# A change to a kernel

A Trainium2 kernel in Tile. Each change is traced through the code before it is run; then its result is given, and at the end why.

## The inputs

From the reference program:

~~~python
D_MODEL = 1024
BATCH = 1
SEQ = 256
DEPTH = 1
DEC_BATCH = 1
DEC_SEQ = 256
PAST_LEN = 128
N_META = 16
SSM_HEADS = 16
SSM_HEAD_DIM = 64
D_SSM = SSM_HEADS * SSM_HEAD_DIM
SSM_GROUPS = 2
HEADS_PER_GROUP = SSM_HEADS // SSM_GROUPS
D_STATE = 128
D_CONV = 5
D_CONV_CH = D_SSM + 2 * SSM_GROUPS * D_STATE
CHUNK = 128
META_PAD = CHUNK - N_META
MLA_HEADS = 8
QK_NOPE_DIM = 64
QK_ROPE_DIM = 32
V_HEAD_DIM = 64
Q_LORA_RANK = 384
KV_LORA_RANK = 256
D_ATTN = MLA_HEADS * V_HEAD_DIM
ROPE_THETA = 10000.0
Q_BLOCK = 128
D_MIX = D_SSM + D_ATTN
SPLIT_Z = D_SSM
SPLIT_XBC = SPLIT_Z + D_CONV_CH
SPLIT_DT = SPLIT_XBC + 2 * SSM_HEADS
SPLIT_CQ = SPLIT_DT + Q_LORA_RANK
SPLIT_CKV = SPLIT_CQ + KV_LORA_RANK
D_IN_PROJ = SPLIT_CKV + QK_ROPE_DIM
PEER_HEADS = 8
N_KEYS = 128
N_EXPERTS = N_KEYS * N_KEYS
PEER_TOPK = 16
D_KEY = 256
D_SUBKEY = D_KEY // 2
PEER_BLOCK = 256
DEEPNORM_ALPHA = (2.0 * DEPTH) ** 0.25
DEEPNORM_BETA = (8.0 * DEPTH) ** -0.25
EPS = 1e-5
~~~

The reference program's inputs, by name, type and shape:

~~~text
x_prompt: float32 [1, 256, 1024]
x_sample: float32 [1, 256, 1024]
meta_tokens: float32 [16, 1024]
ln_in_g: float32 [1024]
ln_in_b: float32 [1024]
w_in: float32 [1, 1024, 3264]
conv_w: float32 [1, 5, 1536]
conv_b: float32 [1, 1536]
dt_bias_fwd: float32 [1, 16]
dt_bias_bwd: float32 [1, 16]
a_log_fwd: float32 [1, 16]
a_log_bwd: float32 [1, 16]
d_skip: float32 [1, 16]
ssm_norm_g: float32 [1, 1024]
q_norm_g: float32 [1, 384]
w_uq: float32 [1, 384, 768]
kv_norm_g: float32 [1, 256]
w_ukv: float32 [1, 256, 1024]
attn_norm_g: float32 [1, 512]
w_out: float32 [1, 1536, 1024]
ln1_g: float32 [1, 1024]
ln1_b: float32 [1, 1024]
peer_w_query: float32 [1, 1024, 2048]
peer_sub_keys: float32 [1, 2, 8, 128, 128]
peer_u: float32 [1, 16384, 1024]
peer_v: float32 [1, 16384, 1024]
ln2_g: float32 [1, 1024]
ln2_b: float32 [1, 1024]
~~~

## The kernel

This version passes the check below. Parts that the changes do not touch are left out, as marked.

~~~python
import itertools
import math
from contextlib import ExitStack
import concourse.bass as bass
import concourse.tile as tile
from concourse import mybir
F32 = mybir.dt.float32
F32R = mybir.dt.float32r
I32 = mybir.dt.int32
F16 = mybir.dt.float16
U32 = mybir.dt.uint32
AF = mybir.ActivationFunctionType
OP = mybir.AluOpType
AX = mybir.AxisListType
PSUM = bass.MemoryType.PSUM
D = 1024
NM = 16
L = 272
T = 256
HS = 16
HA = 8
KEYS = 128
TOPK = 16
EPS = 1e-5
ALPHA = 2.0 ** 0.25
NCAND = 80
BIG = -3.0e38
GT = 3
# ... lines 29 to 85 stand in the diff
    nc.vector.memset(eps, EPS)
    hd = [dram.tile([128, D], F32, name=f"hd{t}") for t in range(4)]
# ... lines 88 to 95 stand in the diff
        lo = p.tile([128, W], F32R, name=x + "lo", bufs=nb)
        nc.scalar.copy(hi[:, :n], raw[:, :n])
        lo_eng.tensor_tensor(lo[:, :n], raw[:, :n], hi[:, :n], op=OP.subtract)
        return hi[:, :n], lo[:, :n]
    def mm3(out, parts, n_done=0, n_all=None):
        n_all = n_all or 3 * len(parts)
        n = n_done
        for ah, al, bh, bl in parts:
# ... lines 104 to 127 stand in the diff
            nc.vector.scalar_tensor_tensor(dst[:P, cl], dst[:P, cl], rs[:P], b[:P, cl], op0=OP.mult, op1=OP.add)
    def transpose_split(pt, src, P, k0, dsts):
        for j in range(4):
            nc.tensor.transpose(pt[:, j, :P], src[:P, (k0 + j) * 128:(k0 + j + 1) * 128], ident[:P, :P])
        for hi, lo in dsts:
            nc.scalar.copy(hi, pt[:, :, :P])
            nc.vector.tensor_tensor(lo, pt[:, :, :P], hi, op=OP.subtract)
    def transpose_gain(pt, src, k0, dst, g):
        for j in range(4):
            nc.tensor.transpose(pt[:, j], src[:, (k0 + j) * 128:(k0 + j + 1) * 128], ident)
        nc.vector.tensor_tensor(dst, pt, g.to_broadcast([128, 4, 128]), op=OP.mult)
    def blk_tile(shape):
# ... lines 140 to 253 stand in the diff
                    nc.tensor.matmul(p2[:, 384:448], PT[:P, j], V[:P, j, h * 64:(h + 1) * 64],
# ... lines 255 to 272 stand in the diff
            mm3(pt, [(hi[:, k], lo[:, k], H[:, k], Lo[:, k]) for k in range(8)])
            if u < 12:
                cv = phw.tile([128, L], F32, name="cv")
                w = convp[:, u]
                nc.scalar.activation(cv, pt, AF.Identity, bias=w[:, 5:6], scale=w[:, 2:3])
                for j in (0, 1, 3, 4):
                    a, b = max(0, 2 - j), L - max(0, j - 2)
                    nc.vector.scalar_tensor_tensor(cv[:, a:b], pt[:, a + j - 2:b + j - 2], w[:, j:j + 1],
                                                   cv[:, a:b], op0=OP.mult, op1=OP.add)
                th = phw.tile([128, L], F32, name="th", bufs=2)
                nc.scalar.activation(th, cv, AF.Tanh)
                nc.vector.scalar_tensor_tensor(xbc[s][:, u], th, 1.0, cv, op0=OP.add, op1=OP.mult)
# ... lines 285 to 298 stand in the diff
                pz = pm()[:, :256]
                mm3(pz, [(H[:, k, sl], Lo[:, k, sl], w[k // 4][0][:, k % 4], w[k // 4][1][:, k % 4])
                         for k in range(8)])
                th = phw.tile([128, L], F32, name="th", bufs=2)[:, :256]
# ... lines 303 to 307 left out
    def step(gen, n=1):
        for _ in range(n):
            if next(gen, None) is None:
                return False
        return True
    def mix(main, *others):
        acc = [0.0] * len(others)
        n = 0
        for _ in main:
            for q, (g, rate) in enumerate(others):
                acc[q] += rate
                while acc[q] >= 1.0:
                    acc[q] -= 1.0
                    step(g)
    sst = ExitStack()
    ss_p = []
    def ssd(s):
# ... lines 325 to 329 left out
        pt = sa()
        for j, (c0, P) in enumerate(TILES):
# ... lines 332 to 354 left out
        rows = sw.tile([128, 512], F32, name="A2", bufs=1)[:HS]
# ... lines 356 to 359 left out
        for j in (1, 2):
            for q, m in enumerate((TI, TE, notTI, notTE)):
                c0 = ((j - 1) * 4 + q) * 32
# ... lines 363 to 378 left out
        yg = [sd.tile([128, D], F32, name=f"y{j}") for j in range(2)]
        ss = small.tile([128, 2, 2], F32, name="ss")
        for g in range(2):
            Bt, Ct = X[:, 8 + g], X[:, 10 + g]
            raw, mf, mb = [], {}, {}
            for j, (c0, P) in enumerate(TILES):
# ... lines 385 to 389 left out
                if j:
                    dcol = slice((j - 1) * 128, j * 128)
                    mf[j] = sw.tile([128, 128], F32, name=f"mf{j}", bufs=1)
                    mb[j] = sw.tile([128, 128], F32, name=f"mb{j}", bufs=1)
# ... lines 394 to 396 left out
            for j, (c0, P) in enumerate(TILES):
# ... lines 398 to 400 left out
                xx = sw.tile([128, 512], F32, name=f"xt{j}", bufs=1)
                nc.scalar.copy(xx[:P], px[:P])
                xt.append(xx)
            hs = slice(g * 8, g * 8 + 8)
# ... lines 405 to 411 stand in the diff
            for j in (1, 2):
                dcol = slice((j - 1) * 128, j * 128)
                pd = sa()
                for q in range(2):
                    R = sw.tile([128, 4, 2, 128], F32, name="R", bufs=1)
                    nc.sync.dma_start(R, bass.AP(tensor=rd.tensor,
                                                 offset=rd.offset + (g * 8 + q * 4) * 512 + (j - 1) * 128,
                                                 ap=[[0, 128], [256, 8], [1, 128]]))
                    A = sw.tile([128, 4, 128], F32, name="A")
                    A2 = quad(sw.tile([128, 512], F32, name="A2", bufs=1))
                    Dm = sw.tile([128, 4, 128], F32, name="Dm")
                    for hh in range(4):
# ... lines 424 to 437 stand in the diff
                    yield 1
                pf = sa()
                x0 = scaled(0, xw[:, j - 1])
                nc.tensor.matmul(pf, raw[0][:NM, dcol], x0[:NM], start=True, stop=(j == 1))
                if j == 2:
                    x1 = scaled(1, xw[:, 2])
                    nc.tensor.matmul(pf, raw[1][:, dcol], x1, start=False, stop=True)
# ... lines 445 to 457 stand in the diff
                    nc.tensor.matmul(pb2, raw[2][:, dcol], x2, start=True, stop=True)
                    t3 = sw.tile([128, 512], F32, name="t2")
                    nc.vector.tensor_tensor(t3.rearrange("p (h d) -> p h d", h=8),
# ... lines 461 to 485 stand in the diff
        for c in range(2):
            cl = slice(c * 512, (c + 1) * 512)
# ... lines 488 to 502 stand in the diff
                    nc.vector.scalar_tensor_tensor(h[t][:, cl], h[t][:, cl], ALPHA, acc[t], op0=OP.mult, op1=OP.add)
        for t in range(2):
            with tc.high_priority(offset=HP):
                layer_norm(h[t], h[t], 128, lq["g"], lq["b"])
                nc.sync.dma_start(x1d[2 * s + t], h[t])
                c0 = (2 * s + t) * 128
                for k0 in (0, 4):
                    transpose_split(quad(at()), h[t], 128, k0,
                                    [(x1T_hi[:, k0:k0 + 4, c0:c0 + 128], x1T_lo[:, k0:k0 + 4, c0:c0 + 128])])
            yield 1
    def queries(s):
# ... lines 514 to 520 stand in the diff
            sl = slice(s * T, (s + 1) * T)
            mm3(pq, [(hi[:, k], lo[:, k], x1T_hi[:, k, sl], x1T_lo[:, k, sl]) for k in range(8)])
            qs = rt2.tile([128, T], F32, name="qs")
            nc.scalar.copy(qs, pq)
            psc = quad(at())
            for t in range(2):
                nc.tensor.matmul(psc[:, t], qs[:, t * 128:(t + 1) * 128], key, start=True, stop=True)
            for t in range(2):
                S = psc[:, t]
                v, ix = tv[2 * s + t][:, hh], ti[2 * s + t][:, hh]
                nc.vector.max(v[:, 0:8], S)
                nc.vector.max_index(ix[:, 0:8], v[:, 0:8], S)
                S2 = rt2.tile([128, 128], F32, name="S2")
                nc.vector.match_replace(S2, v[:, 0:8], S, BIG)
                nc.vector.max(v[:, 8:16], S2)
                nc.vector.max_index(ix[:, 8:16], v[:, 8:16], S2)
            yield 1
    slots, bank = {}, {"f": sa}
    def route(t):
        V = nc.vector
        v = tv[t].rearrange("p (h a) k -> p h a k", a=2)
        cand = rp.tile([128, 8, NCAND], F32, name="cand")
        c0 = 0
        for a0, na, nb in ((0, 1, 16), (1, 1, 16), (2, 2, 8), (4, 4, 4), (8, 8, 2)):
# ... lines 545 to 563 left out
        V.tensor_reduce(sm, sh, axis=AX.X, op=OP.add)
# ... lines 565 to 575 left out
        V.tensor_single_scalar(grp, topp, 4, op=OP.logical_shift_right)
        V.tensor_single_scalar(r, topp, 15, op=OP.bitwise_and)
        V.tensor_scalar(x.bitcast(F32), grp, 1.0, -1.0, op0=OP.max, op1=OP.mult)
        V.tensor_scalar(x, x.bitcast(F32), 5.0, None, op0=OP.add)
        V.tensor_tensor(q, r, x, op=OP.logical_shift_right)
        V.tensor_tensor(x, q, x, op=OP.logical_shift_left)
        V.tensor_tensor(ab[:, 1], r, x, op=OP.subtract)
        nc.gpsimd.memset(q2, 1)
        V.tensor_tensor(x, q2, grp, op=OP.logical_shift_left)
        V.tensor_single_scalar(x, x, 1, op=OP.logical_shift_right)
# ... lines 586 to 590 left out
            eq = rp.tile([128, 8, 16, 16], F16, name="lq")
# ... lines 592 to 612 left out
    def gbuild(t):
        ijT, gl32 = slots[t]
        for b in range(8):
            stg = stgp.tile([128, 128, 16], F32, name="stg", bufs=2)
            for hb in range(2):
                c = b * 16 + hb * 8
                ohb = gb.tile([128, 128, 8], F16, name="ohb")
                oha = gb.tile([128, 128, 8], F16, name="oha")
                ohg = gb.tile([128, 128, 8], F16, name="ohg")
                it, jt, g0, g1 = (ijT[:, x, None, c:c + 8].to_broadcast([128, 128, 8]) for x in range(4))
# ... lines 623 to 633 stand in the diff
                        e = q4 * 4 + q
                        nc.tensor.matmul(pg[:, q], ohb[:, :, e], ohg[:, :, e], start=True, stop=False)
                        nc.tensor.matmul(pg[:, q], ohb[:, :, e], oha[:, :, e], start=False, stop=True)
                    e0 = hb * 8 + q4 * 4
                    nc.scalar.activation(stg[:, :, e0:e0 + 4], pg.rearrange("p q i -> p i q"), AF.Copy,
# ... lines 639 to 685 stand in the diff
    rp2 = rt.enter_context(pool("rp2", 2))
    eidx = gp.tile([128, 128], I32, name="eidx")
# ... lines 688 to 703 stand in the diff
    def gather(tab, n):
        r = dw[0].tile([128, D], F32, name="vraw", bufs=RAWS)
        nc.gpsimd.indirect_dma_start(out=r, out_offset=None, in_=tab,
                                     in_offset=bass.IndirectOffsetOnAxis(ap=eidx[:, n:n + 1], axis=0))
        return r
    def gathered():
# ... lines 710 to 716 left out
        for n in range(128):
            r = gather(i["v"], n)
            nc.vector.scalar_tensor_tensor(x1g, r, act[:, n:n + 1], x1g, op0=OP.mult, op1=OP.add)
            yield 1
# ... lines 721 to 726 stand in the diff
        lo = lo.rearrange("p (k m) -> p k m", k=8)
        pu = pu_bank()[:, :ND]
        mm3(pu, [(hi[:, k], lo[:, k], x1T_hi[:, k, :ND], x1T_lo[:, k, :ND]) for k in range(8)])
# ... lines 730 to 735 stand in the diff
            g = stgp.tile([128, ND // 16, 8, 16], F32, name="stg", bufs=2)
            nc.sync.dma_start(g.rearrange("p b i t -> p b (i t)"),
                              bass.AP(tensor=gd.tensor, offset=gd.offset + c * 16,
                                      ap=[[2048, 128], [128 * 2048, ND // 16], [1, 128]]))
            gblk[c // 8] = g
        hi, lo = stream(i["v"][c * 128:(c + 1) * 128], 1024, nc.vector, (dw[0], "v", RAWS, NL, 1024))
# ... lines 742 to 749 left out
        if c == 0:
            acc.extend(banks(n)() for n in range(2, 8))
        return wh, wl, hi, lo
    def outer(c, t, wh, wl, hi, lo):
        tl = slice(t * 128, (t + 1) * 128)
# ... lines 755 to 779 stand in the diff
    for t in range(3):
        nc.sync.dma_start(xs[:, t], x1d[t])
    for n, v in enumerate(("ln2_g", "ln2_b")):
        nc.scalar.dma_start(gb2[:, n], bcast_row(i[v], D))
# ... lines 784 to 796 left out
def layout(inp):
# ... lines 798 to 809 left out
    z, xb, dt, cq, ckv, kr = (w[:, s:e] for s, e in
# ... lines 811 to 823 left out
    r["w_uv"] = f(ukv[..., 64:].reshape(2, 128, 2, 256).transpose(2, 1, 0, 3).reshape(2, 128, 512))
    r["w_out"] = f(a["w_out"][0].reshape(6, 2, 128, 2, 512).transpose(3, 0, 2, 1, 4).reshape(2, 6, 128, 1024))
    r["w_q"] = f(a["peer_w_query"][0].reshape(8, 128, 16, 128).transpose(2, 1, 0, 3).reshape(16, 128, 1024))
    r["keysT"] = f(a["peer_sub_keys"][0].transpose(3, 1, 0, 2).reshape(128, 16, 128))
# ... lines 828 to 834 stand in the diff
    r["rope"] = f(np.concatenate([np.zeros((64, L), np.float32), c, c, -s, s], 0).astype(np.float32))
    return {k: f(v) for k, v in r.items()}
def kernel(**inputs):
    import numpy as np
# ... lines 839 to 850 left out
~~~

## The check

Each version is built for the chip and then run in the instruction-level simulator with its race detector on. The run must end, and the outputs must be finite and agree with the reference within bounds. A version can fail by a data race, a semaphore race, a deadlock, NaN or inf, wrong values, a read of memory that it has not written, or a refusal by the build. The simulator fills memory that was never written with NaN and refuses most reads of bytes that still belong to an earlier tile. Tile gives a tile its slot at its first write; tiles of one tag take their slots in the order in which the code first writes them, while other ready work may be reordered; a deadlock over slots is found when the kernel is built.

## Change 1, to the kernel above

~~~diff
--- before.py
+++ after.py
@@ -29,57 +29,82 @@
 ND = 384
 GSC = 2.0 ** 14
 LAG = 32
+GBB = 4
+RES = 2
+SPILL = 4
+UPR = 2
 RAWS = 4
 NL = 4
-CRATE = (1.0, 1.4)
+CRATE = 1.5
+NQ = 8
+RQ0 = 0
 TC = {"schedule_with_timeline_sim": True}
-GRATE = 2.3
+GRATE = 1.25
 HP = 400
-G_ACT = (1,)
-G_POOL = (0,)
+P3 = (0, 1, 2)
+BANKS = (((3, 4, 5, 6, 7), (), P3), ((3, 4, 5), (6, 7), P3), ((3, 4, 5), (6, 7), P3), ((3, 4, 5), (6, 7), P3))
+DEL = (3, 0)
+LO = {"w0": "pd", "z0": "p", "w1": "p", "z1": "p", "o0": "p", "o1": "p", "q0": "p", "q1": "p", "a0": "d", "a1": "d"}
+SSA, SSM, SSX, SSY, CN = "p", "p", "p", "p", "p"
+WBUF = ((3, 2), (3, 2))
+ARAW, AHI = 2, 1
+W0 = (12, 13, 14, 15, 16, 17, 8, 9, 10, 11, 0, 1, 2, 3, 4, 5, 6, 7)
+W1 = (12, 8, 9, 10, 11, 13, 14, 15, 16, 17, 0, 1, 2, 3, 4, 5, 6, 7)
+R0, R1 = 1.05, 1.05
+RS = 0.6
+RW, RQ = 0.25, 0.5
+PRE = 10
+GLO = {0: ("p", "a"), 1: ("p", "a"), 2: ("p", "a")}
 TILES = ((0, 16), (16, 128), (144, 128))
 def build(ctx, tc, i, o):
     nc = tc.nc
     const = ctx.enter_context(tc.tile_pool(name="const", bufs=1))
     small = ctx.enter_context(tc.tile_pool(name="small", bufs=2))
     dram = ctx.enter_context(tc.tile_pool(name="dram", bufs=1, space=bass.MemoryType.DRAM))
-    wst = ctx.enter_context(tc.tile_pool(name="wst", bufs=2))
     blk = ctx.enter_context(tc.tile_pool(name="blk", bufs=1))
     def pool(name, bufs, side="left", space=None):
         kw = {"space": space} if space is not None else {"side": side}
         return tc.tile_pool(name=name, bufs=bufs, reuse_waits="tile", **kw)
     def bcast_row(ap, n):
         return bass.AP(tensor=ap.tensor, offset=ap.offset, ap=[[0, 128], [1, n]])
-    def cload(name, shape, src):
+    def cload(name, shape, src, eng=None):
         t = const.tile(shape, F32, name=name)
-        nc.scalar.dma_start(t, src)
+        (eng or nc.sync).dma_start(t, src)
         return t
     ln = ExitStack()
     s1 = ExitStack()
+    wst = [s1.enter_context(pool("wst", 1, "right"))]
     ph = s1.enter_context(pool("ph", 1, "right"))
     phw = s1.enter_context(pool("phw", 3, "right"))
     pha = ln.enter_context(pool("pha", 1))
     lnp = ln.enter_context(pool("lnp", 2))
-    lning = lnp.tile([128, D], F32, name="lning", bufs=1)
-    nc.scalar.dma_start(lning, bcast_row(i["ln_in_g"], D))
-    lninb = lnp.tile([128, D], F32, name="lninb", bufs=1)
-    nc.scalar.dma_start(lninb, bcast_row(i["ln_in_b"], D))
-    mats = cload("mats", [128, 3, 128], i["mats"])
-    ident, TI, TE = mats[:, 0], mats[:, 1], mats[:, 2]
-    chans = cload("chans", [128, 89], i["chans"])
+    xin0 = []
+    lnc = {}
+    def ln_load(t):
+        x = lnp.tile([128, D], F32, name="xin")
+        nc.sync.dma_start(x, i[f"x{t // 2}"][(t % 2) * 128:(t % 2 + 1) * 128])
+        return x
+    xm = lnp.tile([128, 128], F32, name="xm", bufs=1)
+    nc.scalar.dma_start(xm, i["meta"].rearrange("t (s d) -> (t s) d", s=8))
+    mats = cload("mats", [128, 4, 128], i["mats"])
+    xin0.append(ln_load(0))
+    for n, v in (("g", "ln_in_g"), ("b", "ln_in_b")):
+        lnc["m" + n] = lnp.tile([128, 128], F32, name="m" + v, bufs=1)
+        nc.scalar.dma_start(lnc["m" + n], bass.AP(tensor=i[v].tensor, offset=i[v].offset,
+                                                  ap=[[0, 16], [128, 8], [1, 128]]))
+    for n, v in (("g", "ln_in_g"), ("b", "ln_in_b")):
+        lnc[n] = lnp.tile([128, D], F32, name=v, bufs=1)
+        nc.scalar.dma_start(lnc[n], bcast_row(i[v], D))
+        if n == "g":
+            xin0.append(ln_load(1))
+    chans = cload("chans", [128, 89], i["chans"], nc.gpsimd)
+    ident, TI, TE, seg8 = (mats[:, n] for n in range(4))
     chalf = chans[:, :72]
     nc.vector.tensor_scalar(chalf, chalf, 0.5, None, op0=OP.mult)
     convp = chalf.rearrange("p (u c) -> p u c", u=12)
     gq, gkv, gssm, gattn = chans[:, 72:75], chans[:, 75:77], chans[:, 77:85], chans[:, 85:89]
     rope = ph.tile([128, L], F32, name="rope")
-    nc.scalar.dma_start(rope, i["rope"])
-    dtb = cload("dtb", [128, 32], bcast_row(i["dt_bias"], 32))
-    aneg = cload("aneg", [128, 32], bcast_row(i["a_log"], 32))
-    dskip = cload("dskip", [128, HS], bcast_row(i["d_skip"], HS))
-    notTI = const.tile([128, 128], F32, name="notTI")
-    notTE = const.tile([128, 128], F32, name="notTE")
-    nc.gpsimd.tensor_scalar(notTI, TI, -1.0, 1.0, op0=OP.mult, op1=OP.add)
-    nc.gpsimd.tensor_scalar(notTE, TE, -1.0, 1.0, op0=OP.mult, op1=OP.add)
+    nc.gpsimd.dma_start(rope, i["rope"])
     ones = const.tile([128, 128], F32, name="ones")
     nc.vector.memset(ones, 1.0)
     eps = const.tile([128, 1], F32, name="eps")
@@ -88,8 +113,13 @@
     zd = [dram.tile([128, D], F32, name=f"zd{t}") for t in range(4)]
     x1d = [dram.tile([128, D], F32, name=f"x1d{t}") for t in range(4)]
     gd = dram.tile([ND // 16, 128, 2048], F32, name="gd")
+    turn = {}
+    def eng(phase, pattern=None):
+        pattern = pattern or LO[phase]
+        n = turn[phase] = turn.get(phase, -1) + 1
+        return {"d": nc.vector, "p": nc.gpsimd}[pattern[n % len(pattern)]]
     def stream(src, n, lo_eng, own=None):
-        p, x, nr, nb, W = own or (wst, "w", 2, 2, 1024)
+        p, x, nr, nb, W = own or (wst[-1], "w", *WBUF[len(wst) - 1], 1024)
         raw = p.tile([128, W], F32, name=x + "raw", bufs=nr)
         nc.sync.dma_start(raw[:, :n], src)
         hi = p.tile([128, W], F32R, name=x + "hi", bufs=nb)
@@ -104,24 +134,37 @@
             for a, b in ((ah, bh), (ah, bl), (al, bh)):
                 nc.tensor.matmul(out, a, b, start=(n == 0), stop=(n == n_all - 1))
                 n += 1
-    def rstd_of(out, ms, P, scale):
-        w = small.tile([128, 3], F32, name="nr")
-        v, t, y = w[:P, 0:1], w[:P, 1:2], w[:P, 2:3]
-        nc.vector.tensor_scalar(v, ms, scale, EPS, op0=OP.mult, op1=OP.add)
+    def newton(out, w, P, n):
+        v, t, y = (w[:P, q, :n] for q in range(3))
         nc.vector.tensor_single_scalar(t.bitcast(I32), v.bitcast(I32), 1, op=OP.logical_shift_right)
         nc.vector.tensor_scalar(y.bitcast(I32), t.bitcast(I32), -1.0, float(0x5F3759DF), op0=OP.mult, op1=OP.add)
         for it in range(3):
-            nc.vector.scalar_tensor_tensor(t, y, v, y, op0=OP.mult, op1=OP.mult)
+            if n == 1:
+                nc.vector.scalar_tensor_tensor(t, y, v, y, op0=OP.mult, op1=OP.mult)
+            else:
+                nc.vector.tensor_tensor(t, y, v, op=OP.mult)
+                nc.vector.tensor_tensor(t, t, y, op=OP.mult)
             nc.vector.tensor_scalar(t, t, -0.5, 1.5, op0=OP.mult, op1=OP.add)
             nc.vector.tensor_tensor(out if it == 2 else y, y, t, op=OP.mult)
-    def layer_norm(dst, x, P, g, b):
+    def rstd_of(out, ms, P, scale, n=1):
+        w = small.tile([128, 3, 2], F32, name="nr")
+        nc.vector.tensor_scalar(w[:P, 0, :n], ms, scale, EPS, op0=OP.mult, op1=OP.add)
+        newton(out, w, P, n)
+    def rstd_act(out, var, P):
+        nc.scalar.activation(out, var, AF.Sqrt, bias=eps[:P], scale=1.0)
+        nc.vector.reciprocal(out, out)
+    def layer_norm(dst, x, P, g, b, act=False):
         st = small.tile([128, 2, 6], F32, name="ln_st")
         mv = small.tile([128, 2], F32, name="ln_mv")
         rs = small.tile([128, 1], F32, name="ln_rs")
         for c in range(2):
             nc.vector.bn_stats(st[:P, c], x[:P, c * 512:(c + 1) * 512])
         nc.vector.bn_aggr(mv[:P], st[:P])
-        rstd_of(rs[:P], mv[:P, 1:2], P, 1.0)
+        if act:
+            rstd_act(rs[:P], mv[:P, 1:2], P)
+            lnc["rs"] = rs
+        else:
+            rstd_of(rs[:P], mv[:P, 1:2], P, 1.0)
         for c in range(2):
             cl = slice(c * 512, (c + 1) * 512)
             nc.vector.scalar_tensor_tensor(dst[:P, cl], x[:P, cl], mv[:P, 0:1], g[:P, cl], op0=OP.subtract, op1=OP.mult)
@@ -140,114 +183,131 @@
         return blk.tile(shape, F32, name="blk", bufs=4)
     xbc = [blk_tile([128, 12, L]) for _ in range(2)]
     yn = [blk_tile([128, 12, T]) for _ in range(2)]
-    misc = [const.tile([128, L], F32, name="misc0")]
+    misc = [ph.tile([128, L], F32, name="misc0")]
     pp = ctx.enter_context(pool("pp", 1, space=PSUM))
     def banks(*ns):
         it = itertools.cycle(ns)
         return lambda: pp.tile([128, 512], F32, name=f"bank{next(it)}")
-    pm, at, sa, pu_bank = banks(0, 1, 2), banks(3, 4, 5), banks(6, 7), banks(0, 1)
+    pu_bank = banks(0, 1)
+    sets = {}
+    def phase(n):
+        for k, b in enumerate(BANKS[n]):
+            sets[k] = banks(*b)
+    def pm():
+        return sets[2]()
+    def at():
+        return sets[0]()
+    def sa():
+        return sets[1]()
+    phase(0)
     def quad(p):
         return p.rearrange("p (a b) -> p a b", a=4)
     hT = [(q.tile([128, 8, L], F32R, name=f"hTh{s}"), q.tile([128, 8, L], F32R, name=f"hTl{s}"))
           for s, q in ((0, pha), (1, ph))]
     cqkv = {}
+    def ln_meta():
+        st = small.tile([128, 6], F32, name="lm_st")
+        mv = small.tile([128, 4], F32, name="lm_mv")
+        nc.vector.bn_stats(st, xm)
+        nc.vector.bn_aggr(mv[:, 0:2], st)
+        pt = at()
+        nc.tensor.matmul(pt[:, 0:1], seg8, mv[:, 0:1], start=True, stop=True)
+        nc.vector.tensor_copy(mv[:, 2:3], pt[:, 0:1])
+        nc.vector.tensor_tensor(mv[:, 3:4], mv[:, 0:1], mv[:, 2:3], op=OP.subtract)
+        nc.vector.scalar_tensor_tensor(mv[:, 1:2], mv[:, 3:4], mv[:, 3:4], mv[:, 1:2], op0=OP.mult, op1=OP.add)
+        nc.tensor.matmul(pt[:, 2:3], seg8, mv[:, 1:2], start=True, stop=True)
+        rs = small.tile([128, 1], F32, name="ln_rs")
+        rstd_act(rs, pt[:, 2:3], 128)
+        nc.vector.scalar_tensor_tensor(xm, xm, mv[:, 2:3], lnc["mg"], op0=OP.subtract, op1=OP.mult)
+        nc.vector.scalar_tensor_tensor(xm, xm, rs, lnc["mb"], op0=OP.mult, op1=OP.add)
+        pt = at()
+        nc.tensor.transpose(pt[:, :128], xm, ident)
+        for hi, lo in hT:
+            pv = pt[:, :128].rearrange("d (t s) -> d s t", s=8)
+            nc.scalar.copy(hi[:, :, :NM], pv)
+            nc.vector.tensor_tensor(lo[:, :, :NM], pv, hi[:, :, :NM], op=OP.subtract)
     def ln_in(ts):
+        if ts[0] == 0:
+            ln_meta()
+        x = {t: xin0[t] if t < 2 else ln_load(t) for t in ts}
         for t in ts:
-            P = NM if t < 0 else 128
-            x = lnp.tile([128, D], F32, name="xin")
-            nc.sync.dma_start(x[:P], i["meta"] if t < 0 else i[f"x{t // 2}"][(t % 2) * 128:(t % 2 + 1) * 128])
             h = lnp.tile([128, D], F32, name="hln")
-            layer_norm(h, x, P, lning, lninb)
-            if t >= 0:
-                nc.sync.dma_start(hd[t], h)
+            layer_norm(h, x[t], 128, lnc["g"], lnc["b"], t < 2)
+            nc.sync.dma_start(hd[t], h)
+            c0 = NM + (t % 2) * 128
             for k0 in (0, 4):
-                if t < 0:
-                    d = [(hT[s][0][:, k0:k0 + 4, :NM], hT[s][1][:, k0:k0 + 4, :NM]) for s in range(2)]
-                else:
-                    c0 = NM + (t % 2) * 128
-                    d = [(hT[t // 2][0][:, k0:k0 + 4, c0:c0 + 128], hT[t // 2][1][:, k0:k0 + 4, c0:c0 + 128])]
-                transpose_split(quad(at()), h, P, k0, d)
+                hi, lo = hT[t // 2]
+                transpose_split(quad(at()), h, 128, k0, [(hi[:, k0:k0 + 4, c0:c0 + 128], lo[:, k0:k0 + 4, c0:c0 + 128])])
             yield 1
     md = s1.enter_context(pool("md", 1, "right"))
     mw = s1.enter_context(pool("mw", 2, "right"))
-    def A_LO():
-        return nc.vector
+    KT = ((0, 96), (96, 96), (192, 80))
+    sc = 1.0 / math.sqrt(96.0)
     def mla(s):
-        C = cqkv[s]
-        cn_hi = md.tile([128, 5, L], F32R, name="cn_hi")
-        cn_lo = md.tile([128, 5, L], F32R, name="cn_lo")
-        rs = []
-        for a, b in ((0, 3), (3, 5)):
-            pst = pm()
-            for k in range(a, b):
-                sq = mw.tile([128, L], F32, name="sq", bufs=3)
-                nc.scalar.activation(sq, C[:, k], AF.Square)
-                nc.tensor.matmul(pst[:, :L], ones, sq, start=(k == a), stop=(k == b - 1))
-            r = mw.tile([128, L], F32, name="sq", bufs=3)
-            nc.scalar.activation(r, pst[:, :L], AF.Sqrt, bias=eps, scale=1.0 / (128 * (b - a)))
-            rs.append(r)
-        for a, b, g, r in ((0, 3, gq, rs[0]), (3, 5, gkv, rs[1])):
-            nc.vector.reciprocal(r, r)
-            for k in range(a, b):
-                nc.vector.scalar_tensor_tensor(C[:, k], C[:, k], g[:, k - a:k - a + 1], r, op0=OP.mult, op1=OP.mult)
-            nc.scalar.copy(cn_hi[:, a:b], C[:, a:b])
-            nc.gpsimd.tensor_tensor(cn_lo[:, a:b], C[:, a:b], cn_hi[:, a:b], op=OP.subtract)
-        yield 1
-        kT = md.tile([96, HA, L], F32, name="kT")
+        for _ in range(DEL[s]):
+            yield 1
+        cn_hi, cn_lo, rs = cqkv[s]
+        dg = mw.tile([96, 96], F32, name="dg", bufs=1)
+        pR = at()
+        for j, (c0, P) in enumerate(KT):
+            nc.vector.tensor_scalar(dg[:P, :P], ident[:P, :P], rs[:P, 2 + j:3 + j], None, op0=OP.mult)
+            nc.tensor.matmul(pR[:64, c0:c0 + P], ones[:P, :64], dg[:P, :P], start=True, stop=True)
+        Rk = mw.tile([64, L], F32, name="sq", bufs=1)
+        nc.scalar.copy(Rk, pR[:64, :L])
+        scr = small.tile([128, 2], F32, name="scr")
+        nc.vector.tensor_scalar(scr, rs[:, 0:2], sc, None, op0=OP.mult)
+        kT = md.tile([128, HA, L], F32, name="kT")
         V = md.tile([96, 3, 512], F32, name="V")
         kr = mw.tile([32, 3, L], F32, name="qr", bufs=1)
         nc.vector.tensor_tensor(kr[:, 0], misc[s][64:96], rope[64:96], op=OP.mult)
         nc.vector.tensor_tensor(kr[:, 1], misc[s][96:128], rope[96:128], op=OP.mult)
         nc.vector.tensor_tensor(kr[:, 2], kr[:, 0], kr[:, 1], op=OP.add)
         nc.vector.tensor_copy(kT[64:96], kr[:, 2, None, :].to_broadcast([32, HA, L]))
+        nc.scalar.copy(kT[96:128], kr[:, 2, None, :].to_broadcast([32, HA, L]))
         for h in range(HA):
             if h % 2 == 0:
-                khi, klo = stream(i["w_uk"][h // 2], 512, A_LO(), (mw, "a", 2, 1, 512))
+                khi, klo = stream(i["w_uk"][h // 2], 512, eng(f"a{s}"), (mw, "a", ARAW, AHI, 512))
                 khi = khi.rearrange("p (h k m) -> p h k m", h=2, k=2)
                 klo = klo.rearrange("p (h k m) -> p h k m", h=2, k=2)
             pk = pm()
             mm3(pk[:, :L], [(khi[:, h % 2, k], klo[:, h % 2, k], cn_hi[:, 3 + k], cn_lo[:, 3 + k]) for k in range(2)])
-            nc.scalar.copy(kT[0:64, h], pk[0:64, :L])
+            nc.vector.tensor_tensor(kT[0:64, h], pk[0:64, :L], Rk, op=OP.mult)
             if h == 3:
                 yield 1
         for n in range(2):
-            vhi, vlo = stream(i["w_uv"][n], 512, A_LO(), (mw, "a", 2, 1, 512))
+            vhi, vlo = stream(i["w_uv"][n], 512, eng(f"a{s}"), (mw, "a", ARAW, AHI, 512))
             vhi = vhi.rearrange("p (k m) -> p k m", k=2)
             vlo = vlo.rearrange("p (k m) -> p k m", k=2)
-            for j, (c0, P) in enumerate(((0, 96), (96, 96), (192, 80))):
+            for j, (c0, P) in enumerate(KT):
                 pv = pm()[:, :256]
                 mm3(pv[:P], [(cn_hi[:, 3 + k, c0:c0 + P], cn_lo[:, 3 + k, c0:c0 + P], vhi[:, k], vlo[:, k])
                              for k in range(2)])
-                nc.scalar.copy(V[:P, j, n * 256:(n + 1) * 256], pv[:P])
+                nc.scalar.activation(V[:P, j, n * 256:(n + 1) * 256], pv[:P], AF.Copy, scale=rs[:P, 2 + j:3 + j])
         yield 1
         ob = [mw.tile([128, 512], F32, name="ob") for _ in range(2)]
-        sc = 1.0 / math.sqrt(96.0)
         for h in range(HA):
-            qhi, qlo = stream(i["w_uq"][h], 384, A_LO(), (mw, "a", 2, 1, 512))
+            qhi, qlo = stream(i["w_uq"][h], 384, eng(f"a{s}"), (mw, "a", ARAW, AHI, 512))
             qhi = qhi.rearrange("p (k m) -> p k m", k=3)
             qlo = qlo.rearrange("p (k m) -> p k m", k=3)
             pq = pm()
             mm3(pq[:, :T], [(qhi[:, k], qlo[:, k], cn_hi[:, k, NM:], cn_lo[:, k, NM:]) for k in range(3)])
-            qT = mw.tile([96, T], F32, name="qT")
+            qT = mw.tile([128, T], F32, name="qT")
             nc.scalar.copy(qT[0:64], pq[0:64, :T])
-            qr = mw.tile([32, 3, L], F32, name="qr", bufs=1)[:, :2, :T]
-            nc.vector.tensor_tensor(qr[:, 0], pq[64:96, :T], rope[64:96, NM:], op=OP.mult)
-            nc.vector.tensor_tensor(qr[:, 1], pq[96:128, :T], rope[96:128, NM:], op=OP.mult)
-            nc.vector.tensor_tensor(qT[64:96], qr[:, 0], qr[:, 1], op=OP.add)
+            nc.vector.tensor_tensor(qT[64:128], pq[64:128, :T], rope[64:128, NM:], op=OP.mult)
             for t in range(2):
                 ps = at()
                 nc.tensor.matmul(ps[:, :L], qT[:, t * 128:(t + 1) * 128], kT[:, h], start=True, stop=True)
                 mx = small.tile([128, 2], F32, name="mx")
                 nc.vector.tensor_reduce(mx[:, 0:1], ps[:, :L], axis=AX.X, op=OP.max)
-                nc.vector.tensor_scalar(mx[:, 0:1], mx[:, 0:1], -sc, None, op0=OP.mult)
+                nc.vector.tensor_scalar(mx[:, 0:1], mx[:, 0:1], scr[:, t:t + 1], -1.0, op0=OP.mult, op1=OP.mult)
                 Pm = mw.tile([128, 288], F32, name="Pm")
                 nc.gpsimd.memset(Pm[:, L:], 0.0)
-                nc.scalar.activation(Pm[:, :L], ps[:, :L], AF.Exp, bias=mx[:, 0:1], scale=sc, accum_out=mx[:, 1:2])
+                nc.scalar.activation(Pm[:, :L], ps[:, :L], AF.Exp, bias=mx[:, 0:1], scale=scr[:, t:t + 1], accum_out=mx[:, 1:2])
                 p2 = at()
                 for j in range(3):
                     nc.tensor.transpose(p2[:96, j * 128:(j + 1) * 128], Pm[:, j * 96:(j + 1) * 96], ident)
                 PT = mw.tile([96, 3, 128], F32, name="PT")
-                nc.vector.tensor_copy(PT, p2[:96, :384].rearrange("p (a b) -> p a b", a=3))
+                nc.scalar.copy(PT, p2[:96, :384].rearrange("p (a b) -> p a b", a=3))
                 rv = small.tile([128, 1], F32, name="rv")
                 nc.vector.reciprocal(rv, mx[:, 1:2])
                 for j, P in enumerate((96, 96, 80)):
@@ -255,18 +315,19 @@
                                      start=(j == 0), stop=(j == 2))
                 nc.scalar.activation(ob[t][:, h * 64:(h + 1) * 64], p2[:, 384:448], AF.Copy, scale=rv)
                 yield 1
+        r = small.tile([128, 2], F32, name="mlr")
         for t in range(2):
-            jk = mw.tile([128, 512], F16, name="sq", bufs=3)
-            r = small.tile([128, 1], F32, name="mlr")
-            nc.scalar.activation(jk, ob[t], AF.Square, accum_out=r)
-            rstd_of(r, r, 128, 1.0 / 512)
-            nc.vector.tensor_scalar(ob[t], ob[t], r, None, op0=OP.mult)
+            jk = mw.tile([128, 512], F16, name="sq", bufs=1)
+            nc.scalar.activation(jk, ob[t], AF.Square, accum_out=r[:, t:t + 1])
+        rstd_of(r, r, 128, 1.0 / 512, 2)
+        for t in range(2):
+            nc.scalar.activation(ob[t], ob[t], AF.Copy, scale=r[:, t:t + 1])
             transpose_gain(quad(at()), ob[t], 0, yn[s][:, 8:12, t * 128:(t + 1) * 128], gattn[:, :, None])
         yield 1
     def win(s):
         H, Lo = hT[s]
-        for u in (12, 13, 14, 15, 16, 17, 8, 9, 10, 11, 0, 1, 2, 3, 4, 5, 6, 7):
-            hi, lo = stream(i["w_in"][u], 1024, nc.gpsimd)
+        for u in (W1 if s else W0):
+            hi, lo = stream(i["w_in"][u], 1024, eng(f"w{s}"))
             hi = hi.rearrange("p (k m) -> p k m", k=8)
             lo = lo.rearrange("p (k m) -> p k m", k=8)
             pt = pm()[:, :L]
@@ -285,14 +346,37 @@
             elif u == 12:
                 nc.scalar.copy(misc[s], pt)
             else:
-                if u == 13:
-                    cqkv[s] = ph.tile([128, 5, L], F32, name="cqkv")
-                nc.scalar.copy(cqkv[s][:, u - 13], pt)
+                k = u - 13
+                if k == 0:
+                    cqkv[s] = (ph.tile([128, 5, L], F32R, name="cn_hi"), ph.tile([128, 5, L], F32R, name="cn_lo"),
+                               small.tile([128, 5], F32, name="rs"))
+                    pms, sqs = at(), []
+                ch_, cl_, rs = cqkv[s]
+                g = (gq if k < 3 else gkv)[:, k % 3:k % 3 + 1]
+                nc.scalar.activation(ch_[:, k], pt, AF.Copy, scale=g)
+                nc.vector.scalar_tensor_tensor(cl_[:, k], pt, g, ch_[:, k], op0=OP.mult, op1=OP.subtract)
+                sq = phw.tile([128, L], F32, name="sq", bufs=3)
+                nc.scalar.activation(sq, pt, AF.Square)
+                sqs.append(sq)
+                if k in (2, 4):
+                    cols = [(NM + 128 * t, 128) for t in range(2)] if k == 2 else KT
+                    for j, (c0, P) in enumerate(cols):
+                        c = j + (0 if k == 2 else 2)
+                        for n, q in enumerate(sqs):
+                            nc.tensor.matmul(pms[:P, c:c + 1], q[:, c0:c0 + P], ones[:, 0:1],
+                                             start=(n == 0), stop=(n == len(sqs) - 1))
+                    sqs = []
+                if k == 4:
+                    w = small.tile([128, 3, 5], F32, name="nrq")
+                    nc.vector.memset(w[:, 0], 1.0)
+                    for c0, c1, P, m in ((0, 2, 128, 384), (2, 4, 96, 256), (4, 5, 80, 256)):
+                        nc.vector.tensor_scalar(w[:P, 0, c0:c1], pms[:P, c0:c1], 1.0 / m, EPS, op0=OP.mult, op1=OP.add)
+                    newton(rs, w, 128, 5)
             yield 1
         for c in range(4):
             w = []
             for kh in range(2):
-                hi, lo = stream(i["w_z"][2 * c + kh], 1024, nc.gpsimd)
+                hi, lo = stream(i["w_z"][2 * c + kh], 1024, eng(f"z{s}"))
                 w.append((hi.rearrange("p (k m) -> p k m", k=4), lo.rearrange("p (k m) -> p k m", k=4)))
             for t in range(2):
                 sl = slice(NM + t * 128, NM + (t + 1) * 128)
@@ -405,7 +489,7 @@
             def scaled(j, w):
                 P = TILES[j][1]
                 t = sw.tile([128, 512], F32, name="xs_s")
-                nc.gpsimd.tensor_tensor(t[:P].rearrange("p (h d) -> p h d", h=8),
+                eng("ssx", SSX).tensor_tensor(t[:P].rearrange("p (h d) -> p h d", h=8),
                                         xt[j][:P].rearrange("p (h d) -> p h d", h=8),
                                         w[:P, hs, None].to_broadcast([P, 8, 64]), op=OP.mult)
                 return t
@@ -424,14 +508,14 @@
                         h = g * 8 + q * 4 + hh
                         cf = cs[:, (j - 1) * 4, h:h + 1]
                         cb = cs[:, (j - 1) * 4 + 1, HS + h:HS + h + 1]
-                        nc.vector.tensor_scalar(A[:, hh], R[:, hh, 0], cf, 0.0, op0=OP.subtract, op1=OP.min)
+                        nc.scalar.activation(A[:, hh], R[:, hh, 0], AF.Relu, bias=cf, scale=-1.0)
                         nc.vector.tensor_scalar(A2[:, hh], R[:, hh, 1], cb, 0.0, op0=OP.subtract, op1=OP.max)
                         nc.scalar.activation(Dm[:, hh], mf[j], AF.Copy, scale=dt[:, j, h:h + 1])
                         nc.vector.scalar_tensor_tensor(Dm[:, hh], mb[j], dt[:, j, HS + h:HS + h + 1], Dm[:, hh],
                                                        op0=OP.mult, op1=OP.add)
-                    nc.gpsimd.tensor_tensor(A, A, A2, op=OP.subtract)
-                    nc.scalar.activation(A, A, AF.Exp)
-                    nc.gpsimd.tensor_tensor(A, A, Dm, op=OP.mult)
+                    eng("ssa", SSA).tensor_tensor(A, A, A2, op=OP.add)
+                    nc.scalar.activation(A, A, AF.Exp, scale=-1.0)
+                    eng("ssm", SSM).tensor_tensor(A, A, Dm, op=OP.mult)
                     for hh in range(4):
                         sl = slice((q * 4 + hh) * 64, (q * 4 + hh + 1) * 64)
                         nc.tensor.matmul(pd[:, sl], A[:, hh], xt[j][:, sl], start=True, stop=True)
@@ -445,13 +529,13 @@
                 y = yg[j - 1][:, g * 512:(g + 1) * 512]
                 yv = y.rearrange("p (h d) -> p h d", h=8)
                 t2 = sw.tile([128, 512], F32, name="t2")
-                nc.gpsimd.tensor_tensor(t2.rearrange("p (h d) -> p h d", h=8),
+                eng("ssx", SSX).tensor_tensor(t2.rearrange("p (h d) -> p h d", h=8),
                                         xt[j].rearrange("p (h d) -> p h d", h=8),
                                         dskip[:, hs, None].to_broadcast([128, 8, 64]), op=OP.mult)
                 nc.vector.tensor_tensor(yv, pf.rearrange("p (h d) -> p h d", h=8),
                                         ex[:, (j - 1) * 4, hs, None].to_broadcast([128, 8, 64]), op=OP.mult)
                 nc.vector.tensor_tensor(y, pd, y, op=OP.add)
-                nc.gpsimd.tensor_tensor(y, y, t2, op=OP.add)
+                eng("ssy", SSY).tensor_tensor(y, y, t2, op=OP.add)
                 if j == 1:
                     pb2 = sa()
                     x2 = scaled(2, xw[:, 3])
@@ -461,25 +545,34 @@
                                             pb2.rearrange("p (h d) -> p h d", h=8),
                                             ex[:, 3, HS + g * 8:HS + g * 8 + 8, None].to_broadcast([128, 8, 64]),
                                             op=OP.mult)
-                    nc.gpsimd.tensor_tensor(y, y, t3, op=OP.add)
+                    eng("ssy", SSY).tensor_tensor(y, y, t3, op=OP.add)
                 zt = sw.tile([128, 512], F32, name="t2")
                 nc.sync.dma_start(zt, zd[2 * s + j - 1][:, g * 512:(g + 1) * 512])
                 nc.vector.scalar_tensor_tensor(y, y, 0.5, zt, op0=OP.mult, op1=OP.mult)
                 jk = sw.tile([128, 512], F16, name="jk", bufs=1)
                 nc.scalar.activation(jk, y, AF.Square, accum_out=ss[:, j - 1, g:g + 1])
                 yield 1
-        for j in range(2):
-            r = small.tile([128, 1], F32, name="ssr")
-            nc.vector.tensor_tensor(r, ss[:, j, 0:1], ss[:, j, 1:2], op=OP.add)
-            rstd_of(r, r, 128, 1.0 / D)
-            nc.vector.tensor_scalar(yg[j], yg[j], r, None, op0=OP.mult)
-            for k0 in (0, 4):
-                transpose_gain(quad(sa()), yg[j], k0,
-                               yn[s][:, k0:k0 + 4, j * 128:(j + 1) * 128], gssm[:, k0:k0 + 4, None])
+        r = small.tile([128, 2], F32, name="ssr")
+        nc.vector.tensor_tensor(r, ss[:, :, 0], ss[:, :, 1], op=OP.add)
+        rstd_of(r, r, 128, 1.0 / D, 2)
+        for k0 in (0, 4):
+            for j in range(2):
+                ysl = yg[j][:, k0 * 128:(k0 + 4) * 128]
+                if j:
+                    nc.vector.tensor_scalar(ysl, ysl, r[:, j:j + 1], None, op0=OP.mult)
+                else:
+                    nc.scalar.activation(ysl, ysl, AF.Copy, scale=r[:, j:j + 1])
+                transpose_gain(quad(sa()), yg[j], k0, yn[s][:, k0:k0 + 4, j * 128:(j + 1) * 128], gssm[:, k0:k0 + 4, None])
         yield 1
     lq = {}
     def wout(s):
         lp = lq["lp"]
+        yh = blk.tile([128, 12, T], F32R, name="blk", bufs=4)
+        yl = lp.tile([128, 12, T], F32R, name="yl")
+        for k0 in (8, 0, 4):
+            kl = slice(k0, k0 + 4)
+            nc.scalar.copy(yh[:, kl], yn[s][:, kl])
+            nc.vector.tensor_tensor(yl[:, kl], yn[s][:, kl], yh[:, kl], op=OP.subtract)
         h = [lp.tile([128, D], F32, name="hres", bufs=2) for _ in range(2)]
         for t in range(2):
             nc.sync.dma_start(h[t], hd[2 * s + t])
@@ -488,15 +581,11 @@
             acc = [pm() for t in range(2)]
             for n, k in enumerate((8, 9, 10, 11, 0, 1, 2, 3, 4, 5, 6, 7)):
                 if n % 2 == 0:
-                    hi, lo = stream(i["w_out"][c, (k // 2)], 1024, nc.gpsimd if n % 4 or s else nc.vector)
-                yh = lp.tile([128, T], F32R, name="yh", bufs=2)
-                yl = lp.tile([128, T], F32R, name="yl", bufs=2)
-                nc.scalar.copy(yh, yn[s][:, k])
-                nc.vector.tensor_tensor(yl, yn[s][:, k], yh, op=OP.subtract)
+                    hi, lo = stream(i["w_out"][c, (k // 2)], 1024, eng(f"o{s}"))
                 kl = slice((k % 2) * 512, (k % 2 + 1) * 512)
                 for t in range(2):
                     tl = slice(t * 128, (t + 1) * 128)
-                    mm3(acc[t], [(yh[:, tl], yl[:, tl], hi[:, kl], lo[:, kl])], n_done=3 * n, n_all=36)
+                    mm3(acc[t], [(yh[:, k, tl], yl[:, k, tl], hi[:, kl], lo[:, kl])], n_done=3 * n, n_all=36)
                 yield 1
             with tc.high_priority(offset=HP):
                 for t in range(2):
@@ -514,7 +603,7 @@
         for hh in range(16):
             key = rt2.tile([128, 128], F32, name="key")
             nc.sync.dma_start(key, i["keysT"][:, hh])
-            hi, lo = stream(i["w_q"][hh], 1024, nc.gpsimd)
+            hi, lo = stream(i["w_q"][hh], 1024, eng(f"q{s}"))
             hi = hi.rearrange("p (k m) -> p k m", k=8)
             lo = lo.rearrange("p (k m) -> p k m", k=8)
             pq = pm()[:, :T]
@@ -623,11 +712,11 @@
                 nc.vector.tensor_tensor(ohb, iota8, jt, op=OP.is_equal)
                 nc.vector.tensor_tensor(oha, iota8, it, op=OP.is_equal)
                 nc.vector.tensor_tensor(ohg, oha, g0, op=OP.mult)
-                if hb in G_ACT:
+                if GLO[t][hb] == "a":
                     for e in range(8):
                         nc.scalar.activation(oha[:, :, e], oha[:, :, e], AF.Copy, scale=gl32[:, c + e:c + e + 1])
                 else:
-                    (nc.gpsimd if hb in G_POOL else nc.vector).tensor_tensor(oha, oha, g1, op=OP.mult)
+                    (nc.gpsimd if GLO[t][hb] == "p" else nc.vector).tensor_tensor(oha, oha, g1, op=OP.mult)
                 for q4 in range(2):
                     pg = quad(bank["f"]())
                     for q in range(4):
@@ -639,47 +728,64 @@
                                          scale=1.0 / GSC)
                 yield 1
             nc.scalar.dma_start(gd[t * 8 + b], stg.rearrange("p i t -> p (i t)"))
-    for _ in ln_in((-1, 0, 1)):
+    for _ in ln_in((0, 1)):
         pass
+    warm = small.tile([128, 1], F32, name="warm")
+    nc.scalar.activation(warm, lnc["rs"], AF.Exp)
     lnb = ln_in((2, 3))
     w0, a0 = win(0), None
     for n in range(6):
         step(w0)
         if n >= 4:
             step(lnb)
-    mix(w0, (mla0 := mla(0), 1.05))
+    mix(w0, (mla0 := mla(0), R0))
     step(mla0, 100)
     step(lnb, 10)
     ln.close()
+    phase(1)
     ss_p.extend((sst.enter_context(pool("sd", 1)), sst.enter_context(pool("sw", 2))))
     misc.append(ss_p[0].tile([128, L], F32, name="misc1"))
+    dtb, aneg, dskip = (ss_p[0].tile([128, n], F32, name=f"head{q}") for q, n in enumerate((32, 32, HS)))
+    for t, v, n in ((dtb, "dt_bias", 32), (aneg, "a_log", 32), (dskip, "d_skip", HS)):
+        nc.sync.dma_start(t, bcast_row(i[v], n))
+    notTI = ss_p[0].tile([128, 128], F32, name="notTI")
+    notTE = ss_p[0].tile([128, 128], F32, name="notTE")
+    nc.gpsimd.tensor_scalar(notTI, TI, -1.0, 1.0, op0=OP.mult, op1=OP.add)
+    nc.gpsimd.tensor_scalar(notTE, TE, -1.0, 1.0, op0=OP.mult, op1=OP.add)
     nc.scalar.activation(aneg, aneg, AF.Exp)
     nc.vector.tensor_scalar(aneg, aneg, -1.0, None, op0=OP.mult)
     w1, sd0 = win(1), ssd(0)
-    for n in range(6):
+    for n in range(PRE):
         step(w1)
         step(sd0)
-    mix(w1, (mla1 := mla(1), 1.05), (sd0, 0.6))
+    mix(w1, (mla1 := mla(1), R1), (sd0, RS))
     step(sd0, 100)
     step(mla1, 100)
     s1.close()
+    phase(2)
     xt_pool = ctx.enter_context(pool("x1Tp", 1, "right"))
     x1T_hi = xt_pool.tile([128, 8, 512], F32R, name="x1T_hi")
     x1T_lo = xt_pool.tile([128, 8, 512], F32R, name="x1T_lo")
+    wst.append(ctx.enter_context(pool("wst2", 1, "right")))
     rt = ExitStack()
     rt1 = rt.enter_context(pool("rt1", 1, "right"))
     rt2 = rt.enter_context(pool("rt2", 2, "right"))
     tv = [rt1.tile([128, 16, 16], F32, name=f"tv{t}") for t in range(4)]
     ti = [rt1.tile([128, 16, 16], U32, name=f"ti{t}") for t in range(4)]
-    lp = lq["lp"] = rt.enter_context(pool("lp", 1, "right"))
+    lps = ExitStack()
+    lp = lq["lp"] = lps.enter_context(pool("lp", 1, "right"))
     for n, v in (("g", "ln1_g"), ("b", "ln1_b")):
         lq[n] = lp.tile([128, D], F32, name=v)
         nc.scalar.dma_start(lq[n], bcast_row(i[v], D))
     sd1 = ssd(1)
-    mix(wout(0), (sd1, 0.25))
-    mix(queries(0), (sd1, 0.5))
+    mix(wout(0), (sd1, RW))
+    q0 = queries(0)
+    for _ in range(NQ):
+        step(q0)
+        step(sd1)
     step(sd1, 100)
     sst.close()
+    phase(3)
     gp = ctx.enter_context(pool("gp", 1))
     stgp = ctx.enter_context(pool("stgp", 1))
     rp = rt.enter_context(pool("rp", 1))
@@ -688,16 +794,21 @@
     ggate = gp.tile([128, 128], F32, name="ggate")
     iotaA = rp.tile([128, 16, 16], F16, name="iotaA")
     nc.gpsimd.iota(iotaA, pattern=[[1, 16], [0, 16]], base=0, channel_multiplier=0, allow_small_or_imprecise_dtypes=True)
-    gb = rt.enter_context(pool("gb", 2))
-    iota8 = gb.tile([128, 128, 8], F16, name="iota8", bufs=1)
-    nc.gpsimd.iota(iota8, pattern=[[1, 128], [0, 8]], base=0, channel_multiplier=0, allow_small_or_imprecise_dtypes=True)
     def chain(*parts):
         for f, t in parts:
             for _ in f(t):
                 yield 1
-    ch = chain((route, 0), (gbuild, 0), (route, 1), (gbuild, 1))
-    mix(wout(1), (ch, CRATE[0]))
-    mix(queries(1), (ch, CRATE[1]))
+    ch = chain((route, 0))
+    for _ in wout(1):
+        step(q0, RQ0)
+    for _ in q0:
+        step(ch)
+    lps.close()
+    gb = rt.enter_context(pool("gb", GBB, "right"))
+    iota8 = gb.tile([128, 128, 8], F16, name="iota8", bufs=1)
+    nc.gpsimd.iota(iota8, pattern=[[1, 128], [0, 8]], base=0, channel_multiplier=0, allow_small_or_imprecise_dtypes=True)
+    ch = itertools.chain(ch, chain((gbuild, 0), (route, 1), (gbuild, 1)))
+    mix(queries(1), (ch, CRATE))
     x1g = gp.tile([128, D], F32, name="x1g")
     nc.sync.dma_start(x1g, x1d[GT])
     act = gp.tile([128, 128], F32, name="act")
@@ -721,6 +832,10 @@
     gg = gathered()
     bank["f"] = banks(2, 3, 4, 5, 6, 7)
     hblk, gblk, dw = {}, {}, []
+    hdr = {g: dram.tile([128, 8 * ND], F32, name=f"hdr{g}") for g in range(RES, RES + SPILL)}
+    def reload(g):
+        hblk[g] = blk_tile([128, 8, ND])
+        nc.sync.dma_start(hblk[g].rearrange("p c t -> p (c t)"), hdr[g])
     def up(c):
         hi, lo = stream(i["uT"][c], 1024, nc.gpsimd)
         hi = hi.rearrange("p (k m) -> p k m", k=8)
@@ -730,6 +845,8 @@
         if c % 8 == 0:
             hblk[c // 8] = blk_tile([128, 8, ND])
         nc.scalar.activation(hblk[c // 8][:, c % 8], pu, AF.Gelu)
+        if c % 8 == 7 and c // 8 in hdr:
+            nc.sync.dma_start(hdr[c // 8], hblk[c // 8].rearrange("p c t -> p (c t)"))
     acc = []
     def down(c):
         if c % 8 == 0:
@@ -755,25 +872,36 @@
         for q in range(2):
             ql = slice(q * 512, (q + 1) * 512)
             mm3(acc[2 * t + q], [(wh[:, tl], wl[:, tl], hi[:, ql], lo[:, ql])], n_done=3 * c, n_all=384)
-    n, cu, gacc = 0, 0, 0.0
+    n, cu = 0, 0
     for _ in itertools.chain(ch, chain((route, 2), (gbuild, 2), (route, 3))):
         n += 1
-        if n % 2 == 0 and cu < LAG:
+        if n % UPR == 0 and cu < 8 * (RES + SPILL):
             up(cu)
             cu += 1
     rt.close()
     dw.append(ctx.enter_context(pool("dw", 2, "right")))
+    while cu < 8 * (RES + SPILL):
+        up(cu)
+        cu += 1
+    def pace(x):
+        pace.acc += x
+        while pace.acc >= 1.0:
+            pace.acc -= 1.0
+            step(gg)
+    pace.acc = 0.0
     for c in range(128 - NL):
+        if c % 8 == 0:
+            for g in (2, 3) if c == 0 else (c // 8 + 3,):
+                if g in hdr:
+                    reload(g)
         while cu < min(128, 8 * (c // 8 + 3) + c % 8 + 1):
             up(cu)
             cu += 1
+            pace(GRATE)
         ops = down(c)
         for t in range(3):
             outer(c, t, *ops)
-        gacc += GRATE
-        while gacc >= 1.0:
-            gacc -= 1.0
-            step(gg)
+        pace(GRATE)
     step(gg, 1000)
     xs = blk_tile([128, 3, D])
     gb2 = blk_tile([128, 2, D])
@@ -828,7 +956,8 @@
     r["u"], r["v"] = a["peer_u"][0], a["peer_v"][0]
     r["uT"] = r["u"].reshape(128, 128, 8, 128).transpose(0, 3, 2, 1).reshape(128, 128, 1024)
     u = np.arange(128)
-    r["mats"] = f(np.stack([np.eye(128), u[:, None] <= u[None], u[:, None] < u[None]], 1).astype(np.float32))
+    r["mats"] = f(np.stack([np.eye(128), u[:, None] <= u[None], u[:, None] < u[None],
+                           (u[:, None] // 8 == u[None] // 8) / 8.0], 1).astype(np.float32))
     inv = np.float32(10000.0) ** (-np.arange(16, dtype=np.float32) / np.float32(16))
     ang = np.arange(L, dtype=np.float32)[:, None] * inv[None]
     c, s = np.cos(ang).T, np.sin(ang).T
~~~

### Trace

1. Hunks in the diff's order.
 - Constants: NQ = 8, RQ0 = 0, RES = 2, SPILL = 4, bank sets per phase, and engine patterns `LO`.
 - Setup: `wst` becomes a list of right-side pools. `xm`, `xin0` and `lnc` are new, `mats` gains `seg8`, and `notTI`/`dtb` move to the `sd` pool.
 - `eng`, `newton`, `rstd_of` with n columns, and `rstd_act`.
 - `phase(n)` rebinds `at`, `sa` and `pm`.
 - `ln_meta` normalises the 16 meta rows as 128 rows of 128.
 - `mla`: the norm moves out to `Rk`, `scr` and the V scale. `kT`/`qT` grow to 128 partitions.
 - `win`: writes `cn_hi`, `cn_lo`, `rs` and `pms`.
 - `ssd`: Relu form, both rstds together.
 - `wout`: `yh` is a `blk` tile, `yl` whole.
 - `gbuild`: engine by `GLO`.
 - Driver: `q0` is split, `ch` starts earlier, `lps` closes early, `gb` goes right.
 - `up` spills to `hdr`, and `reload` brings groups back.
 - `mats` in `layout`.

2. `ln_meta`. Is the layout right? `xm` row t·8+s holds features s·128..s·128+127 of token t. `seg8` is block-diagonal at 1/8, so its products give the mean of each token's eight rows. The variance is the mean of (row variance + squared offset), formed by `mv[:, 3:4], mv[:, 3:4], mv[:, 1:2]`. The transpose is read through `"d (t s) -> d s t"`, which gives [128, 8, 16] and matches `hi[:, :, :NM]`. `eps` is set by its memset before this runs. Closed.

3. `win`: can `pms` lose its bank while open? In phase 0 `at` cycles 3,4,5,6,7. `ln_in((0, 1))` takes six tiles: 3,4,5,6,7,3. `pms` takes bank 4 at u=13, and the `lnb` step after u=16 takes 5 and 6. u=17 ends the group, and the next `lnb` step takes 7 and 3. Bank 4 is not asked for in between. For s=1, `W1` reaches u=17 at its tenth item, PRE = 10 steps run only `w1` and `sd0`, and `sd0` uses `sa` on 6 and 7. Each column's accumulation finishes before the next column's `start`, so the bits that `first_mm` clears over the bank (the Trainium skill's PSUM page) cost no sum.

4. `newton(rs, w, 128, 5)`: are all rows defined? `nc.vector.memset(w[:, 0], 1.0)` fills v, then columns 0:2 on 128 rows, 2:4 on 96 and 4 on 80 are replaced from exactly the rows that the matmuls wrote. Closed by the memset.

5. `mla`: is the score the same? `qT[64:128]` holds the cosine and sine products separately, while `kT[64:96]` and `kT[96:128]` both hold `kr[:, 2]`. The 128-row contraction therefore sums the two halves. The nope rows of k carry `Rk`, the rope rows stay unscaled, and q's rstd enters by `scr`. All 128 rows of both operands are written. `Rk` and `jk` share tag `sq` with one buffer; the last read of `Rk` is at h=7 of the key loop, well before `jk`.

6. `ssd`: Relu(cf − R) = −min(R − cf, 0). Adding `A2` and taking exp with scale −1 gives the old exponent. `r` is [128, 2] from `ss[:, :, 0]` and `ss[:, :, 1]`; column j scales `yg[j]`. Values unchanged.

7. `wout`: the fifth `blk` tile. Slots hold xbc0, xbc1, yn0, yn1. xbc0's last reader is `ssd(0)`, drained by `step(sd0, 100)` before `wout(0)`. `yh` needs 12·256·4 = 12288 bytes in a 13056-byte slot. For s=1, yh0 and yn0 are free after `wout(0)`. No cycle.

8. Spill. Before `rt.close()` and just after it, `up` covers c = 0..47, groups 0 to 5. Groups 2 to 5 go to `hdr`; 4 and 5 take the slots of 2 and 3 once their stores finish. At c=0, groups 2 and 3 are reloaded into the slots of 4 and 5. At c=8 group 4 takes group 0's slot, and at c=16 group 5 takes group 1's. At c=24 the limit is 8·6+0+1 = 49, so `up(48)` opens group 6 in group 2's slot. Four live at a time throughout.

9. Driver order for `q0`. Is `tv[0]` whole before `route(0)` reads it? `queries(0)` runs `for hh in range(16)` with one `yield 1` per head, and writes `v, ix = tv[2 * s + t][:, hh], ti[2 * s + t][:, hh]`. The loop `for _ in range(NQ)` steps it eight times: heads 0 to 7.

10. Next, `for _ in wout(1): step(q0, RQ0)` with RQ0 = 0 runs `range(0)`, so no head is added. Then `for _ in q0: step(ch)`. Its first trip traces head 8 and then calls `step(ch)`, where `ch = chain((route, 0))`. Heads 9 to 15 of `tv[0]` have not been traced.

11. What does that first step of `route(0)` reach? Its printed head is `v = tv[t].rearrange("p (h a) k -> p h a k", a=2)`, `cand` of [128, 8, NCAND], then the loop over `(0, 1, 16)` and so on. No yield stands before the loop. The loop's body is left out, so the exact operands are not visible, but `cand` has all eight route heads, and these are built from `tv` pairs 0..15. With heads 0..8 present, pairs (0,1) to (6,7) are complete; pair (8,9) lacks its second half, and pairs (10,11) to (14,15) are missing.

12. Could Tile put the reads behind the later writes? Its dependencies come from traced access history, so a read traced first becomes the earlier side: the write of head 9 waits for that read, not the reverse. In the old driver `mix(queries(0), ...)` ran to its end before any `route`, and that ordering has been removed. On a middle trip (head 12) `route(0)` is further along, still short of heads 13 to 15. On the last trip (head 15) it has long since formed `cand`.

13. What lies in those bytes? `rt1` is a right-side pool, opened after `s1.close()` released the right-side pools `wst`, `ph`, `phw`, `md` and `mw`. Each `tv` tile is 16·16·4 = 1024 bytes per partition, and only heads 0..8 have been written. The rest is either never written (NaN) or an earlier tile's bytes, which the simulator refuses.

14. Remaining places. `lps` sits above `rt2` on the right and closes before `gb` opens there, so the pool order holds. `GLO[t][hb]` covers t = 0..2, as `gbuild` is called. `acc` takes banks 2 to 7 only after the builds finish, and `pu_bank` stays on 0 and 1.

15. Weighing: the premature `route(0)` is fixed by trace order, hence present on every schedule, and precedes the expert phase. The forecast is a read of `tv[0]` heads not yet written. NaN reaching a result is the lesser alternative, should the simulator let the read through.

Verdict before the run: it reads memory that it has not written, or goes out of bounds (chance of passing: 6 in 100).

### Result

The version read memory that it had not written, or went out of bounds.

~~~text
RuntimeError: Attempt to read data for sbuf tensor tv0_4216 (id: 652) accessed memory that's potentially conflicting with
  - V_2845 (line 260, 
~~~

## Trying a fix

Steps 10 to 13 found it: `tv0_4216` is `tv[0]`, read by `route(0)` before all heads are written, and `V_2845` is the earlier `md` tile of `mla`; the message is cut there. `q0` must be exhausted before `ch` starts; later routes already follow their queries.

~~~diff
--- before.py
+++ after.py
@@ -802,6 +802,5 @@
     for _ in wout(1):
         step(q0, RQ0)
-    for _ in q0:
-        step(ch)
+    step(q0, 100)
     lps.close()
     gb = rt.enter_context(pool("gb", GBB, "right"))
~~~

`step(q0, 100)` traces heads 8 to 15 before any step of `ch`, so `route(0)` waits for all sixteen writes. `route(0)` then starts inside `mix(queries(1), (ch, CRATE))`, and what is left passes to the later chain, where `up` stays capped at 48. Pools and tile sizes stay the same. The remaining risk is a fault in the spill, the gather pacing or the values, which the first stop hid. Chance of passing: 77 in 100.

The patched version passed the check.

The run confirms that ending `queries(0)` first removes the early read, and the simulated outputs then agree; the patched version was not run on a chip. It cures the fault. It gives up the interleaving of heads 8 to 15 with `route(0)`, and `ch` now starts in `mix(queries(1), (ch, CRATE))`; the split of `q0` around `wout(1)` remains. Each head has to be traced before `route(0)` reads it, and the lines of `route` that read the heads are left out. Advancing `q0` during `wout(1)` through `RQ0` is untried.

## Why change 1 failed

The deciding rule is the check's own: most reads of bytes that still belong to an earlier tile are refused. The order of the reads and writes comes from the code. Before the change, `mix(queries(0), (sd1, 0.5))` ran to its end ahead of any `route`.

On a chip, dependencies follow traced order, so `route(0)` would pick its candidates from stale bytes: wrong routing (not run).

The trace in hindsight. Steps 9 to 13 decided the case. Step 11 rested on the left-out loop body of `route` and on the absence of a yield before it; the failing run settles that an early read of `tv[0]` does happen.

Of step 13's two possibilities, "potentially conflicting" settles the read for an earlier tile's bytes. Step 12's middle and last trips are guesses at how far `route(0)` would have gone, since its yields are not printed. Step 1's "`ch` starts earlier" holds only against the end of `queries(0)`: the old driver first stepped `ch` in `mix(wout(1), (ch, CRATE[0]))`, and change 1 steps it only after `wout(1)`.

The pass of the patched version also supports, in the simulator, the closures of steps 2 to 8, whose lines it keeps.

To carry over. When a change interleaves two generators that used to run one after the other, count how many items the producer has traced at each step of the consumer, from its first, and compare that with the range that the step reads.
